# A change to a kernel

A Trainium2 kernel in Tile. Each change is traced through the code before it is run; then its result is given, and at the end why.

## The inputs

From the reference program:

~~~python
D_MODEL = 1024
BATCH = 1
SEQ = 2048
DEPTH = 1
MLSTM_HEADS = 4
MLSTM_HEAD_DIM = 128
MLSTM_WIDTH = MLSTM_HEADS * MLSTM_HEAD_DIM
MLSTM_CHUNK = 128
N_GATES = 4 * MLSTM_HEADS
MLA_HEADS = 4
QK_NOPE = 128
QK_ROPE = 64
V_HEAD = 128
Q_LORA = 256
KV_LORA = 128
MLA_WIDTH = MLA_HEADS * V_HEAD
Q_BLOCK = 128
ROPE_THETA = 10000.0
D_MIX = MLSTM_WIDTH + MLA_WIDTH
OFF_Q = 0
OFF_K = OFF_Q + MLSTM_WIDTH
OFF_V = OFF_K + MLSTM_WIDTH
OFF_O = OFF_V + MLSTM_WIDTH
OFF_G = OFF_O + MLSTM_WIDTH
OFF_CQ = OFF_G + N_GATES
OFF_CKV = OFF_CQ + Q_LORA
OFF_KR = OFF_CKV + KV_LORA
IN_COLS = OFF_KR + QK_ROPE
D_FF = 2816
CONV_WIDTH = 3
PLE_DIM = 256
EPS = 1e-6
kernel_name = 'hybrid_mlstm_mla_convffn_block'
_drawn_inputs = setup_inputs
def setup_inputs(seed: int = 0) -> dict:
    key = jax.random.key(seed)
    ks = jax.random.split(key, 24)
    f32 = jnp.float32
    def nrm(k, shape, scale):
        return jax.random.normal(k, shape, f32) * scale
    def gain(k, shape):
        return 1.0 + 0.02 * jax.random.normal(k, shape, f32)
    gate_i = nrm(ks[4], (DEPTH, 2, MLSTM_HEADS), 0.1)
    gate_f = jnp.linspace(3.0, 6.0, MLSTM_HEADS, dtype=f32) + nrm(ks[5], (DEPTH, 2, MLSTM_HEADS), 0.1)
    b_gates = jnp.stack([gate_i, gate_f], axis=2).reshape(DEPTH, N_GATES)
    return {
        'x': nrm(ks[0], (BATCH, SEQ, D_MODEL), 1.0),
        'p': nrm(ks[1], (DEPTH, BATCH, SEQ, PLE_DIM), 1.0),
        'ln_mix_g': gain(ks[2], (DEPTH, D_MODEL)),
        'w_in': nrm(ks[3], (DEPTH, D_MODEL, IN_COLS), D_MODEL ** -0.5),
        'b_gates': b_gates,
        'conv_qk_w': nrm(ks[6], (DEPTH, CONV_WIDTH, 2 * MLSTM_WIDTH), CONV_WIDTH ** -0.5),
        'conv_qk_b': nrm(ks[7], (DEPTH, 2 * MLSTM_WIDTH), 0.02),
        'mlstm_norm_g': gain(ks[8], (DEPTH, MLSTM_WIDTH)),
        'q_norm_g': gain(ks[9], (DEPTH, Q_LORA)),
        'w_uq': nrm(ks[10], (DEPTH, Q_LORA, MLA_HEADS * (QK_NOPE + QK_ROPE)), Q_LORA ** -0.5),
        'kv_norm_g': gain(ks[11], (DEPTH, KV_LORA)),
        'w_ukv': nrm(ks[12], (DEPTH, KV_LORA, MLA_HEADS * (QK_NOPE + V_HEAD)), KV_LORA ** -0.5),
        'w_out': nrm(ks[13], (DEPTH, D_MIX, D_MODEL), D_MIX ** -0.5),
        'ln_ffn_g': gain(ks[14], (DEPTH, D_MODEL)),
        'w_up': nrm(ks[15], (DEPTH, D_MODEL, 2 * D_FF), D_MODEL ** -0.5),
        'conv_ffn_w': nrm(ks[16], (DEPTH, CONV_WIDTH, 2 * D_FF), CONV_WIDTH ** -0.5),
        'conv_ffn_b': nrm(ks[17], (DEPTH, 2 * D_FF), 0.02),
        'w_down': nrm(ks[18], (DEPTH, D_FF, D_MODEL), D_FF ** -0.5),
        'ple_norm_g': gain(ks[19], (DEPTH, D_MODEL)),
        'w_ple_gate': nrm(ks[20], (DEPTH, D_MODEL, D_MODEL), D_MODEL ** -0.5),
        'w_ple_proj': nrm(ks[21], (DEPTH, PLE_DIM, D_MODEL), PLE_DIM ** -0.5),
        'ple_post_g': gain(ks[22], (DEPTH, D_MODEL)),
        'final_g': gain(ks[23], (D_MODEL,)),
    }
def setup_inputs(seed=0):
    import zlib
    import numpy as np
    out = dict(_drawn_inputs(seed))
    spreads = {}
    factors = {'ln_mix_g': 4.211,
     'conv_qk_b': 64.0,
     'mlstm_norm_g': 31.963,
     'q_norm_g': 8.0,
     'kv_norm_g': 8.0,
     'ln_ffn_g': 4.344,
     'conv_ffn_b': 4.432,
     'ple_norm_g': 64.0,
     'ple_post_g': 56.512,
     'final_g': 8.462}
    for name, (base, spread) in spreads.items():
        noise = np.random.default_rng([zlib.crc32(name.encode()), seed]).standard_normal(out[name].shape)
        drawn = base * np.exp(spread * noise) if base else spread * noise
        out[name] = __import__('jax').numpy.asarray(drawn.astype(out[name].dtype))
    for name, factor in factors.items():
        out[name] = (out[name] * factor).astype(out[name].dtype)
    return out
~~~

## The kernel

This version passes the check below. Parts that the changes do not touch are left out, as marked.

~~~python
from contextlib import ExitStack
import itertools
from itertools import chain
import concourse.bass as bass
import concourse.tile as tile
from concourse import mybir
from concourse.masks import make_identity
from concourse._compat import with_exitstack
F32 = mybir.dt.float32
F32R = mybir.dt.float32r
BF16 = mybir.dt.bfloat16
AF = mybir.ActivationFunctionType
# ... lines 13 to 16 left out
P = 128
S = 2048
D = 1024
KT = D // P
NT = S // P
NH = 4
# ... lines 23 to 32 left out
SB = 512
LAG_T, LAG_X, LAG_R = 1, 2, 2
# ... lines 35 to 37 left out
def pause(n):
    for _ in range(n):
        yield
def _f(ap):
    return ap.bitcast(F32)
def _rot(kind, idx):
    idx = list(idx)
    i = 0
    while True:
        yield f"{kind}{idx[i % len(idx)]}"
        i += 1
class Block:
    def __init__(self, ctx, tc, d):
# ... lines 51 to 53 left out
        self.pw = ctx.enter_context(tc.tile_pool(name="pw", bufs=1))
        self.cst = ctx.enter_context(tc.tile_pool(name="cst", bufs=1))
        self.sm1 = ctx.enter_context(tc.tile_pool(name="sm1", bufs=1))
        self.smp = ctx.enter_context(tc.tile_pool(name="smp", bufs=12))
        self.place = ctx.enter_context(tc.tile_pool(name="place", bufs=1))
# ... lines 59 to 65 left out
        self.qk_d = dt([NT, P, 8, P], F32, name="qk_d")
        self.v_d = dt([NT, P, 512], F32, name="v_d")
        self.o_d = dt([NT, P, 512], F32, name="o_d")
        self.rest_d = dt([P, 4, S], F32, name="rest_d")
# ... lines 70 to 72 left out
        self.wo_d = dt([NH, P, D], F32, name="wo_d")
        self.cb_d = dt([NT, P, NH, 129], F32, name="cb_d")
        self.kn_d = dt([NT, P, NH, P], F32, name="kn_d")
        self.row_d = dt([P, 2, P], F32, name="row_d")
        self.r_d = dt([S], F32, name="r_d")
        self.y_d = dt([NT, P, 8, P], F32, name="y_d")
        self.h1_d = dt([NT, P, D], F32, name="h1_d")
        self.x2_d = dt([P, KT, S], F32, name="x2_d")
        self.t_d = dt([2, 4, P, 4, 512], F32, name="t_d")
        self.s_d = dt([NC2, 2, P, D], F32, name="s_d")
        self.hid_d = dt([NC2, P, S], F32, name="hid_d")
        self.h2_d = dt([NT, P, D], F32, name="h2_d")
    def at(self, tag, shape, dt=F32, name=None):
        pool = {"x": self.px, "w": self.pw}.get(tag[0], self.place)
        return pool.tile(shape, dt, name=name or f"pl_{tag}", tag=tag)
# ... lines 88 to 116 left out
    def run(self, out):
        def pools(es, side, *names):
            for n, b in names:
                setattr(self, "p" + n, es.enter_context(self.tc.tile_pool(
                    name=n, bufs=b, space=PSUM, side=side, reuse_waits="tile")))
# ... lines 122 to 125 left out
        self.attend(chain(tail, self.mlstm()))
# ... lines 127 to 143 left out
    def in_proj(self):
# ... lines 145 to 147 left out
        wrot, rrot, trot, srot = _rot("w", range(9)), _rot("w", range(9, 13)), _rot("t", range(4)), _rot("s", range(3))
        w_in = d["w_in"][0].rearrange("(a b p) c -> a p b c", b=2, p=P)
        def load_w(c0, n, before=None):
            out, raws = [], []
            def load(k2):
                raw = self.at(next(rrot), [P, 2, 512], name="wraw")
                nc.sync.dma_start(raw[:, :, :n], w_in[k2, :, :, c0:c0 + n])
                raws.append(raw)
# ... lines 156 to 159 left out
            for k2 in range(KT // 2):
# ... lines 161 to 163 left out
                for b in range(2):
                    w = self.at(next(wrot), [P, 2, 512], F32R, "wsp")
                    self.split_g(raw[:, b, :n], gcol[:, 2 * k2 + b:2 * k2 + b + 1], w[:, 0, :n], w[:, 1, :n])
                    out.append(w)
            return out
        def nat(st, ws, n):
            ps = self.bank()
            c, o = st // 4, (st % 4) * P
            for kt in range(KT):
                f, k = divmod(kt, 4)
                self.mm3(ps[:, :n], xh[c][f][:, k, o:o + P], xl[c][f][:, k, o:o + P],
                         ws[kt][:, 0, :n], ws[kt][:, 1, :n], kt == 0, kt == KT - 1)
# ... lines 176 to 182 stand in the diff
            nc.scalar.activation(sq, x_t, AF.Square)
            ss = self.at("t7", [P, 4, P], name="x_ss")
            nc.vector.tensor_tensor(ss, sq[:, 0:4], sq[:, 4:8], op=ALU.add)
            nc.vector.tensor_tensor(ss[:, 0:2], ss[:, 0:2], ss[:, 2:4], op=ALU.add)
            ps = self.pml.tile([P, 4], F32, name="ssp", tag="ml")
            for i in range(2):
# ... lines 189 to 196 left out
        def rest(st):
# ... lines 198 to 204 left out
            sc = self.at(next(srot), [P, 6, 32], name="sc6")
            nc.sync.dma_start(sc[:, 0:2], d["rope"][st * P:(st + 1) * P])
            cos, sin, tt = sc[:, 0], sc[:, 1], sc[:, 2:6]
# ... lines 208 to 217 left out
            nc.vector.tensor_tensor(tt[:, 0, :], x1, cos, op=ALU.mult)
            nc.vector.tensor_tensor(tt[:, 1, :], x2, sin, op=ALU.mult)
            nc.vector.tensor_tensor(tt[:, 2, :], x2, cos, op=ALU.mult)
            nc.vector.tensor_tensor(tt[:, 3, :], x1, sin, op=ALU.mult)
            nc.vector.tensor_tensor(nn[:, 384:416], tt[:, 0, :], tt[:, 1, :], op=ALU.subtract)
            nc.vector.tensor_tensor(nn[:, 416:448], tt[:, 2, :], tt[:, 3, :], op=ALU.add)
            nc.vector.tensor_copy(nn[:, 448:512], nn[:, 384:448])
            return nn
        def turn_rest(st, nn):
            pt = self.ppv.tile([P, 4, P], F32, name="rtp", tag="pv")
            for j in range(4):
# ... lines 229 to 235 stand in the diff
        ones = self.cst.tile([P, 4], F32, name="ones")
        nc.vector.memset(ones, 1.0)
        nq, xq = {}, {}
        def turn_in(st):
            x_t = xq.pop(st)
            split_x(st, x_t)
# ... lines 242 to 245 left out
        for st in range(NT + LAG_X):
# ... lines 247 to 251 left out
                self.row_bcast(gn[:, 256:384], d["kv_norm_g"][0], 128)
                bg = self.row_bcast(self.cst.tile([P, 16], F32, name="bg"), d["b_gates"][0], 16)
            if 1 <= st < NT:
                turn_in(st)
            if 0 <= st - LAG_X < NT:
                nq[st - LAG_X] = rest(st - LAG_X)
# ... lines 258 to 263 stand in the diff
            if st < LAG_R:
                turn_rest(NT - LAG_R + st, nq.pop(NT - LAG_R + st))
# ... lines 266 to 271 stand in the diff
            ps = nat(st, ws, 512)
            t = self.at(next(trot), [P, 512], name="vo")
# ... lines 274 to 279 stand in the diff
        pc = self.tbank([P, 32])
        nc.tensor.transpose(pc, cw, self.ident[:32, :32])
# ... lines 282 to 288 stand in the diff
            nc.sync.dma_start(raw, d["w_in"][0, :, j * P:(j + 1) * P].rearrange("(k p) c -> p k c", p=P))
            out = []
            for f in range(2):
                w = self.at(next(wrot), [P, 4, 2, P], F32R, "wqk")
                for k in range(4):
                    kt = 4 * f + k
                    self.split_g(raw[:, kt], gcol[:, kt:kt + 1], w[:, k, 0], w[:, k, 1])
                out.append(w)
            return out
# ... lines 298 to 304 stand in the diff
        def block(j, c, bank):
            ws, h = wqk[j], c // 2
            if (j, h) not in us:
                u = us[j, h] = self.at(next(urot), [P, H + 2], name="u")
                e = h * (H + 1)
                nc.vector.memset(u[:, e:e + 1], 0.0)
            ps = bank()
            for kt in range(KT):
                f, k = divmod(kt, 4)
                self.mm3(ps, ws[f][:, k, 0], ws[f][:, k, 1], xh[c][f][:, k, :], xl[c][f][:, k, :],
                         kt == 0, kt == KT - 1)
                if kt % 2 and kt < KT - 1:
                    pump()
            o = (c % 2) * 512
            nc.vector.tensor_tensor(us[j, h][:, 1 + o:513 + o], ps, rrow[h][:, o:o + 512], op=ALU.mult)
            if c in (1, 2) and (j, 1 - h) in us:
                u = us[j, 0], us[j, 1]
                nc.vector.tensor_copy(u[1][:, 0:1], u[0][:, H:H + 1])
# ... lines 323 to 336 stand in the diff
            for j in range(6):
                wqk[j + 1] = load_qk(j + 1)
                for c in range(4):
                    block(j, c, self.bank)
                    if c:
                        conv(j, c - 1)
                conv(j, 3)
# ... lines 344 to 346 left out
            for _ in side:
                pass
# ... lines 349 to 351 left out
            conv(6, 3)
# ... lines 353 to 356 left out
            conv(6, 2)
            conv(7, 3)
            att = self.attend_begin()
            next(att)
            vals = [self.load_kv(2 + i, w) for i, w in enumerate(("w5", "w7"))]
            block(6, 0, self.bank)
            conv(6, 1)
# ... lines 364 to 378 stand in the diff
        self.ng = getattr(self, "ng", -1) + 1
        pool, tag = ((self.ptr, "tr"), (self.ppv, "pv"), (self.ptr, "tr"), (self.pml, "ml"))[self.ng % 4]
        return pool.tile(shape or [P, 512], F32, name=name, tag=tag)
    def load_kr(self):
        raws = []
        for c in range(2):
            raws.append(self.at(("w5", "w7")[c], [P, 1024], name="krr"))
            self.nc.sync.dma_start(raws[c], self.rest_d[:, 3, c * 1024:(c + 1) * 1024])
        return raws
    def split_kr(self, raws):
        self.kr2, self.krl = [self.at(f"x{14 + i}", [P, S], F32R, f"kr{i}") for i in range(2)]
        for c in range(4):
            sl = slice(c * 512, (c + 1) * 512)
            self.split(raws[c // 2][:, (c % 2) * 512:(c % 2) * 512 + 512], self.kr2[:, sl], self.krl[:, sl])
    def load_kv(self, i, place):
        raw = self.at(place, [P, 1024], name="kvr")
        hs = slice((i % 2) * 1024, (i % 2) * 1024 + 1024)
        self.nc.sync.dma_start(raw, self.vv_d.rearrange("p k c -> p (k c)")[:, hs] if i // 2 else self.rest_d[:, 2, hs])
        return raw
    def split_kv(self, raws, quarters):
        for i in quarters:
# ... lines 400 to 407 left out
            for e in range(2):
                sl = slice((i % 2) * 1024 + e * 512, (i % 2) * 1024 + e * 512 + 512)
                self.split(raws[i % 2][:, e * 512:e * 512 + 512], hi[:, sl], lo[:, sl])
    def absorb(self):
        nc, d = self.nc, self.d
        mm = nc.tensor.matmul
        uq = self.at("w3", [P, NH, 256], name="uqt")
        nc.sync.dma_start(uq, d["w_uq_turned"])
        uk, uv = [self.at(("t4", "t5")[i], [P, NH, P], name="ukvt") for i in range(2)]
        for i, t in enumerate((uk, uv)):
            nc.sync.dma_start(t, d["w_ukv_turned"][:, i])
        self.wqr = []
        for kt in range(2):
            r = self.at(("w13", "w4")[kt], [P, 768], name="wqr")
            nc.sync.dma_start(r, d["w_uq"][0, kt * P:(kt + 1) * P, :])
            self.wqr.append(r)
        def load(h):
            r = self.at("w8", [P, D], name="wor")
# ... lines 426 to 432 stand in the diff
                mm(ps[:, h], uq[:, h, kt * P:(kt + 1) * P], uk[:, h], start=True, stop=True)
            nc.scalar.copy(self.wqr[kt].rearrange("p (h c) -> p h c", h=NH)[:, :, 0:P], ps)
            yield
        for h in range(NH):
            wh, wl = [self.at(t, [P, D], F32R, "woa") for t in ("w5", "w7")]
            self.split(raw, wh, wl)
            if h + 1 < NH:
                raw = load(h + 1)
            us = self.at(f"s{h % 2}", [P, 2, P], F32R, "uvs")
            self.split(uv[:, h], us[:, 0], us[:, 1])
            yield from pause(2)
            for hf in range(2):
# ... lines 445 to 453 stand in the diff
        wq = []
        for kt in range(2):
            w = [self.at(("w3", "w5", "w7", "w2")[2 * kt + i], [P, 768], F32R, "wq") for i in range(2)]
            self.split(self.wqr[kt], w[0], w[1])
            wq.append(w)
        rw = lambda kt, i: wq[kt][i].rearrange("p (h c) -> p h c", h=NH)[:, :, P:192]
        def load(c):
            raw = self.at("t4", [P, 2, 256], name="qraw")
            nc.sync.dma_start(raw, self.rest_d[:, 0:2, c * 256:(c + 1) * 256])
            return raw
        raw = load(0)
        for _ in range(3):
            yield
        for c in range(8):
            sl = slice(c * 256, (c + 1) * 256)
# ... lines 469 to 479 left out
            for t in range(2):
                ts = slice(t * P, (t + 1) * P)
                ps = self.gbank([P, NH, 64], "qpr")
                for kt in range(2):
                    self.mm3(ps, ch[:, kt, ts], cl[:, kt, ts], rw(kt, 0), rw(kt, 1), kt == 0, kt == 1)
# ... lines 485 to 487 left out
                tt = self.at("t5", [P, 4, NH, 32], name="qtt")
                ro = self.at("s2", [P, NH, 64], name="qro")
                sr = self.at("t6", [P, NH, P], name="qsr")
                nc.vector.tensor_tensor(tt[:, 0], x1, cos, op=ALU.mult)
                nc.vector.tensor_tensor(tt[:, 1], x2, sin, op=ALU.mult)
                nc.vector.tensor_tensor(tt[:, 2], x2, cos, op=ALU.mult)
                nc.vector.tensor_tensor(tt[:, 3], x1, sin, op=ALU.mult)
                nc.vector.tensor_tensor(ro[:, :, 0:32], tt[:, 0], tt[:, 1], op=ALU.subtract)
                nc.vector.tensor_tensor(ro[:, :, 32:64], tt[:, 2], tt[:, 3], op=ALU.add)
# ... lines 497 to 500 left out
                for i in range(2):
                    h = 2 * t + i
                    ws = slice(h * 192, h * 192 + P)
# ... lines 504 to 512 left out
                so = so2[:, t]
                nc.scalar.copy(so.bitcast(F32R), p2)
                nc.sync.dma_start(self.q_d[:, c, :, 1, ts].rearrange("h p t -> p h t"), so)
            nc.sync.dma_start(self.q_d[:, c, :, 0, :].rearrange("h p t -> p h t"), o)
    def gates(self):
        nc = self.nc
# ... lines 519 to 526 stand in the diff
        V = nc.vector
        pbank = lambda: self.pml.tile([P, P], F32, name="gps", tag="ml")
        def flip(dst, src):
            V.tensor_copy(dst[0:64], src[0:64])
            V.tensor_copy(dst[64:128], src[64:128, ::-1])
# ... lines 532 to 538 stand in the diff
            flip(o, pt)
            return o
        zero, sel, selt = tl(), tl(), tl()
        V.memset(zero, 0.0)
        V.memset(sel, 0.0)
        cm = self.sm1.tile([P, 16], F32, name="cm")
# ... lines 545 to 547 left out
        gi = yield from to_units(0)
        gf = yield from to_units(1)
# ... lines 550 to 564 left out
        V.tensor_scalar(lf, gf, 0.0, None, op0=ALU.min)
        V.scalar_tensor_tensor(lf, pl, -2.0, lf, op0=ALU.mult, op1=ALU.add)
        g, b, m = tl(), tl(), tl()
        V.tensor_tensor_scan(g, zero, lf, 0.0, op0=ALU.add, op1=ALU.add)
        V.tensor_tensor(b, gi, g, op=ALU.subtract)
        V.tensor_tensor_scan(m, b, b, -3.0e38, op0=ALU.max, op1=ALU.max)
# ... lines 571 to 577 stand in the diff
        V.tensor_copy(rr, pt)
        ms = self.sm1.tile([P, 17], F32, name="ms")
        V.memset(ms[:, 0:1], 0.0)
# ... lines 581 to 587 stand in the diff
        V.tensor_tensor(mg[:, 0], pt, cm, op=ALU.mult)
        V.tensor_reduce(mp, mg[:, 0], axis=AX.X, op=ALU.add)
        pt = pbank()
        nc.tensor.transpose(pt, o, self.ident)
        V.tensor_copy(cols["b"], pt)
        mu, it, em, wl = tl(), tl(), tl(), tl()
        V.tensor_scalar(mu, m, mp, None, op0=ALU.max)
        V.tensor_scalar(nml, mu[:, P - 1:P], -1.0, None, op0=ALU.mult)
        nc.scalar.activation(it, mu, AF.Exp, bias=mp, scale=-1.0)
        V.tensor_tensor(em, g, mu, op=ALU.add)
        nc.scalar.activation(em, em, AF.Exp, scale=-1.0)
        nc.scalar.activation(wl, b, AF.Exp, bias=nml)
        nc.scalar.activation(so, mp, AF.Exp, bias=nml)
        for i, t in enumerate((mu, it)):
# ... lines 602 to 618 stand in the diff
    def mlstm(self):
        nc = self.nc
        mm = nc.tensor.matmul
        hc = lambda n, r, j: self.cols[n].rearrange("p (r c h) -> p r c h", r=2, h=NH)[:, r, j]
        mbank = lambda s: self.pml.tile(s, F32, name="mb", tag="ml")
        def load_v(c):
# ... lines 625 to 633 left out
        def state(r, j, kk, v1, old, new):
            kn, kw = kk[:, 0], kk[:, 1]
            nc.vector.scalar_tensor_tensor(kw, kn, KSCALE, hc("w", r, j).unsqueeze(2).broadcast_to([P, NH, P]),
                                           op0=ALU.mult, op1=ALU.mult)
            yield from pause(3)
            for hp in range(2):
# ... lines 640 to 648 left out
                yield from pause(2)
# ... lines 650 to 652 left out
        def load_k(c):
            kT = self.at(f"w{5 + c % 2}", [P, NH, P], name="kTb")
            nc.sync.dma_start(kT, self.qk_d[c, :, 4:8, :])
            return kT, load_v(c)
        nxt = load_k(NT - 1)
        yield from pause(5)
        for c in range(NT - 1, 0, -1):
# ... lines 660 to 666 stand in the diff
            nc.sync.dma_start(self.cb_d[c - 1], new)
            cb = new
        cf = self.at("t2", [P, NH, 129], name="cf")
        nc.vector.memset(cf, 0.0)
        for c in range(NT):
            qk = self.at(f"w{5 + c % 2}", [P, 8, P], name="qk")
            nc.sync.dma_start(qk, self.qk_d[c])
# ... lines 674 to 677 left out
            for r in range(2):
# ... lines 679 to 682 left out
                rows.append(rw)
            og = self.at("t6", [P, 512], name="og")
            nc.sync.dma_start(og, self.o_d[c])
            if c < NT - 1:
                kk = self.at("w12", [P, 2, NH, P], name="kk")
                if c == 0:
                    turn_k(kk[:, 0], qk[:, 4:8, :])
                else:
                    nc.sync.dma_start(kk[:, 0], self.kn_d[c])
# ... lines 692 to 709 left out
            yield from pause(4)
            cst = [cf, cb]
            den = self.stat(8, "den").rearrange("p (r h) -> p r h", r=2)
            hy = self.at("w11", [P, 2, NH, P], name="hy")
            hh = hy[:, 0]
            for r in range(2):
                j = c if r == 0 else NT - 1 - c
                for hp in range(2):
# ... lines 718 to 722 left out
                    hs = slice(hp * 2, hp * 2 + 2)
# ... lines 724 to 734 left out
                    yield from pause(3)
            if c < NT - 1:
                cn = self.at(f"t{2 + (c + 1) % 2}", [P, NH, 129], name="cf")
                yield from state(0, c, kk, v1, cf, cn)
                cf = cn
            ssq = self.stat(4, "dsq")
            for h in range(NH):
                nc.scalar.activation(hy[:, 1, h, :], hh[:, h, :], AF.Square, accum_out=ssq[:, h:h + 1])
            r4 = self.rsq(ssq, NH, 1.0 / P)
            for h in range(NH):
                nc.vector.scalar_tensor_tensor(hh[:, h, :], hh[:, h, :], r4[:, h:h + 1], og[:, h * P:(h + 1) * P],
                                               op0=ALU.mult, op1=ALU.mult)
            yield from pause(4)
            pt = mbank([P, NH, P])
# ... lines 749 to 755 stand in the diff
        mm = nc.tensor.matmul
        prot, kh, kl, qv = _rot("w", (2, 1, 0)), self.kh, self.kl, {}
        rsums = self.gt.rearrange("p a b -> p (a b)")
        def load_q(h, pr):
            q = self.at(f"w{4 - pr % 2}", [P, 4, 256], F32R, "q_t")
            nc.sync.dma_start(_f(q[:, 2:4]), self.q_d[h, pr])
            qv[h, pr] = q
        def split_q(h, pr):
            q = qv[h, pr]
            self.split(_f(q[:, 2]), q[:, 0], q[:, 1])
        class Tile:
            pass
        def score_bank(s, kb):
# ... lines 769 to 771 left out
            ks = slice(kb * 512, (kb + 1) * 512)
# ... lines 773 to 779 left out
            s.banks.append(ps)
# ... lines 781 to 790 left out
        def expo(s, kb):
            if kb % 2 == 0:
                s.pe = self.at(next(prot), [P, 2, 512], name="pe")
            nc.scalar.activation(s.pe[:, kb % 2], s.banks[kb], AF.Exp, bias=s.nm, scale=ASCALE,
                                 accum_out=s.rs[:, kb:kb + 1])
            s.p.append(s.pe[:, kb % 2])
# ... lines 797 to 815 left out
    def attend(self, side):
# ... lines 817 to 820 left out
        ptrot = chain(itertools.islice(_rot("x", (8, 9, 4, 5, 6, 7, 0, 1, 2, 3)), 100), _rot("x", (8, 9, 4, 5, 6, 7)))
        class Tile:
            pass
        def transp(s, kb, pts):
            o = (s.qt % 2) * P
            if s.qt % 2 == 0:
                pts.append(self.at(next(ptrot), [P, 2, 4, 256], F32R, "pt"))
# ... lines 828 to 831 left out
        def pv(w, half):
            h, pr, pts = w.h, w.pr, w.pts
            if half == 0:
                w.ps = self.ppv.tile([P, 256], F32, name="ppv", tag="pv")
            vh, vl = self.vh, self.vl
            for kb in (2 * half, 2 * half + 1):
                for j in range(4):
                    kt = kb * 4 + j
                    ks = slice(kt * P, (kt + 1) * P)
                    self.mm3(w.ps, vh[:, ks], vl[:, ks], pts[kb][:, 0, j, :], pts[kb][:, 1, j, :],
                             kt == 0, kt == NT - 1)
            if half == 1:
# ... lines 844 to 850 stand in the diff
        due = [0.0]
        def pump():
            due[0] += rate
            if due[0] >= 1:
                next(side, None)
                due[0] -= 1
        rsums = self.gt.rearrange("p a b -> p (a b)")
        def sums(half):
            pt = self.tbank([NH * 8, P])
            nc.tensor.transpose(pt, rsums[:, half * NH * 8:(half + 1) * NH * 8], self.ident)
            o = self.at("u2", [NH * 8, P], name="ri")
            nc.scalar.copy(o, pt)
            nc.sync.dma_start(self.ri_d[half * 8:half * 8 + 8].rearrange("c h t -> (c h) t"), o)
        cur, self.wo = self.first, []
        pts, pend = [], None
        for i, (h, qt) in enumerate(seq):
# ... lines 867 to 877 left out
            if nxt is None:
                self.ps0 = self.pml.tile([P, 512], F32, name="wo0", tag="ml")
                self.out_mm(self.ps0, self.y0, range(4), slice(0, 512))
            for op in order:
# ... lines 882 to 893 left out
                elif op == "V" and qt % 2:
                    pend = Tile()
                    pend.h, pend.pr, pend.pts = h, qt // 2, pts
# ... lines 897 to 904 left out
        for _ in side:
            pass
# ... lines 907 to 912 left out
    def transpose_out(self, xn, otag, dst, two=True):
        nc = self.nc
        if two:
            pt = self.two([P, KT, P], "nt_p")
            pt = (pt[:, 0:4], pt[:, 4:8])
        else:
            pt = (self.tbank(), self.tbank())
        xo = self.at(otag, [P, KT, P], name="nt_o")
        for f in range(2):
            for j in range(4):
# ... lines 923 to 929 stand in the diff
        nc.sync.dma_start(raw, self.d["w_out"][0, k * P:(k + 1) * P, :] if k < 4 else self.wo_d[k - 4])
        w = self.at(f"x{k}", [P, 2, D], F32R, f"wo{k}")
        self.split(raw, w[:, 0], w[:, 1])
        self.wo.append(w)
    def load_y(self, c):
        yr = self.at(f"w{5 + c % 2}", [P, 8, P], name="yr")
        self.nc.sync.dma_start(yr, self.y_d[c])
        rb = self.row_bcast(self.at(f"u{c % 2}", [P, 512], name="rb"), self.ri_d[c].rearrange("h t -> (h t)"), 512)
        ya = yr[:, 4:8].rearrange("p h t -> p (h t)")
        self.nc.vector.tensor_tensor(ya, ya, rb, op=ALU.mult)
# ... lines 940 to 944 left out
        for f in range(2):
            ys.append(self.at(("w4", "w9")[f], [P, 2, 4, P], F32R, "yhl"))
            self.split(yr[:, 4 * f:4 * f + 4], ys[f][:, 0], ys[f][:, 1])
        return ys
    def out_mm(self, ps, y, ks, fs):
        for k in ks:
            w = self.wo[k]
            yk = y[k // 4][:, :, k % 4]
            self.mm3(ps, yk[:, 0], yk[:, 1], w[:, 0, fs], w[:, 1, fs], k == 0, k == KT - 1)
    def out_proj(self):
# ... lines 955 to 959 left out
        for k in range(4, KT):
# ... lines 961 to 964 left out
        self.orot = _rot("t", range(6))
        sums = self.sums(0)
        for c in range(NT):
# ... lines 968 to 973 left out
            if 9 <= c < 13:
                next(sums)
# ... lines 976 to 980 left out
            for hf in range(2):
                fs = slice(hf * 512, (hf + 1) * 512)
                begun = c == 0 and hf == 0
                ps = self.ps0 if begun else self.bank()
                self.out_mm(ps, y, range(4 if begun else 0, KT), fs)
                nc.vector.tensor_tensor(xt[:, fs], xt[:, fs], ps, op=ALU.add)
# ... lines 987 to 990 left out
            prev = (xt, "w11", self.x2_d[:, :, c * P:(c + 1) * P])
            y, xt = nxt
        self.pending = prev
    def load_taps(self):
        d = self.d
        self.cw = []
        for a in range(4):
# ... lines 998 to 1000 left out
            self.cw.append(cw)
    def ffn_taps(self):
        nc = self.nc
        nct = 2 * NC2
        self.taps = self.cst.tile([P, 4, nct], F32, name="fcw")
        self.edge = self.cst.tile([P, nct, 2], F32, name="edge")
        for a, cw in enumerate(self.cw):
            pc = self.tbank([P, nct])
            nc.tensor.transpose(pc, cw, self.ident[:nct, :nct])
            nc.vector.tensor_copy(self.taps[:, a, :], pc)
    OPX = {"B11": (8, 9), "T1": (12, 13), "T2": (14, 15), "B21": (0, 1), "T3": (2, 3), "T4": (4, 5), "B22": (6, 7)}
    PAIRS = (("w3", "w4"), ("x10",), ("w5", "w6"), ("x11",), ("w8", "w9"))
    def sums(self, b):
# ... lines 1014 to 1017 left out
        for k in range(4):
            r = []
            for i in range(4):
                kt, o = k + i // 2 * 4, t0 + i % 2 * SB
                r.append(self.at(f"t{i}", [P, SB], name="tsum"))
                nc.sync.dma_start(r[i], self.x2_d[:, kt, o:o + SB])
            b11, b12, b21, b22 = r
            tt = nc.vector.tensor_tensor
# ... lines 1026 to 1028 left out
            tt(b12, b12, b11, op=ALU.subtract)
            tt(b22, b22, b12, op=ALU.subtract)
            tt(b11, b22, b11, op=ALU.subtract)
            tt(b21, b21, b22, op=ALU.subtract)
# ... lines 1033 to 1039 left out
    def op_places(self, n):
        return [self.at(f"x{x}", [P, 4, SB], F32R, f"op{e}") for x, e in zip(self.OPX[n], "hl")]
    def load_op(self, b, n):
        hi, lo = self.xop[n] = self.op_places(n)
        for k in range(4):
            raw = self.at(next(self.orot), [P, SB], name="opr")
# ... lines 1046 to 1053 left out
    def up_load(self, i):
        nc = self.nc
        b, c = divmod(i, NC2)
        w = lambda half, k0, k1: self.d["w_up"][0, k0 * P:k1 * P, (half * NC2 + c) * P:(half * NC2 + c + 1) * P].rearrange(
# ... lines 1058 to 1060 left out
        if b == 0:
            g, v = [self.at(t, [P, KT, P], name="fwr") for t in tags[i % 2 * 2:i % 2 * 2 + 2]]
            nc.sync.dma_start(g, w(0, 0, KT))
            nc.sync.dma_start(v, w(1, 0, KT))
            self.raw[i] = g, v
            return
        g = self.at(tags[0], [P, KT, P], name="fwr")
        nc.sync.dma_start(g, w(0, 0, KT))
        v = self.at(tags[1], [P, 4, P], name="fwr")
        nc.sync.dma_start(v, w(1, 4, KT))
# ... lines 1071 to 1084 left out
    def up_prep(self, i):
# ... lines 1086 to 1093 left out
        d = self.at(("w2", "w10")[i % 2], [P, 2, SB], F32R, "fwd")
# ... lines 1095 to 1098 left out
        else:
            sv, sg = flat(raw[1]), g
            lo, hi = slice(0, SB), slice(SB, D)
            tt = nc.vector.tensor_tensor
            tt(sv[:, hi], sv[:, lo], sv[:, hi], op=ALU.add)
            tt(sv[:, lo], g[:, lo], sv[:, lo], op=ALU.subtract)
        ops["S3"], ops["S1"] = self.up_pair(sv)
        if not b:
            nc.sync.dma_start(self.s_d[c, 0], sv)
            tt(sg[:, lo], sv[:, hi], sg[:, lo], op=ALU.subtract)
            tt(sg[:, hi], sg[:, hi], sg[:, lo], op=ALU.subtract)
# ... lines 1110 to 1114 left out
    def up(self):
        nc = self.nc
        taps, edge = self.taps, self.edge
        tt = nc.vector.tensor_tensor
        T = slice(0, SB), slice(SB, 2 * SB)
        class Pair:
            pass
        def prod(out, w, x, more=False):
            wh, wl = w
            xh, xl = self.xop[x]
            for k in range(4):
                ks = slice(k * P, (k + 1) * P)
                self.mm3(out, wh[:, ks], wl[:, ks], xh[:, k], xl[:, k], not more and k == 0, k == 3, more)
        def load(b, n):
            for _ in self.load_op(b, n):
                pass
        def rest(s):
            prod(s.y, s.ops["A22"], "T4", True)
            tt(s.uv[:, 2:2 + SB], s.p1, s.y, op=ALU.add)
            prod(s.z, s.ops["S4"], "B22", True)
            tt(s.ug[:, 2 + SB:2 + 2 * SB], s.ug[:, 2 + SB:2 + 2 * SB], s.z, op=ALU.add)
        def conv(s):
            b, c = divmod(s.i, NC2)
            ts = []
            for half, u in enumerate((s.ug, s.uv)):
                ct = half * NC2 + c
                if b:
# ... lines 1142 to 1148 stand in the diff
                                                   op0=ALU.mult, op1=ALU.add)
                nc.scalar.copy(edge[:, ct], u[:, 2 * SB:2 * SB + 2])
# ... lines 1151 to 1161 stand in the diff
                self.pend_o = self.at(otag, [P, KT, P], name="nt_o")
            pt = s.spare.rearrange("p (k t) -> p k t", t=P)
            for j in range(4):
                kt = f * 4 + j
                nc.tensor.transpose(pt[:, j, :], xn[:, kt * P:(kt + 1) * P], self.ident)
            nc.scalar.copy(self.pend_o[:, f * 4:f * 4 + 4], pt)
            if f:
                nc.sync.dma_start(dst, self.pend_o)
        prev, n = None, 2 * NC2
        sums = self.sums(1)
        for i in range(n):
# ... lines 1173 to 1177 left out
            x, s.y, s.z, s.spare = xy[:, 0], xy[:, 1], zs[:, 0], zs[:, 1]
            prod(x, s.ops["A11"], "B11")
            s.p1 = self.at(f"t{6 + i % 2}", [P, SB], name="p1")
            nc.scalar.copy(s.p1, x)
            if first:
                load(0, "B21")
# ... lines 1184 to 1189 stand in the diff
                turn(s, 1)
            if prev:
                rest(prev)
            if i == NC2:
# ... lines 1194 to 1199 stand in the diff
                load(0, "T3")
            if last:
                load(1, "T2")
            if i + 1 < n:
                self.up_prep(i + 1)
            if i + 2 < n:
# ... lines 1206 to 1212 left out
            if prev:
                conv(prev)
            prod(s.y, s.ops["S3"], "T3", True)
            s.uv = self.at("u2", [P, 2 * SB + 2], name="uv")
            tt(s.uv[:, 2 + SB:2 + 2 * SB], s.p1, s.y, op=ALU.add)
            tt(s.uv[:, 2 + SB:2 + 2 * SB], s.uv[:, 2 + SB:2 + 2 * SB], s.z, op=ALU.add)
            if first:
                load(0, "T4")
                load(0, "B22")
            if last:
                load(1, "T3")
# ... lines 1224 to 1231 stand in the diff
        e = self.cst.tile([P, 2, nct], F32, name="elast")
        self.hl = self.cst.tile([P, NC2], F32, name="hlast")
        tt(e[:, 0], edge[:, :, 0], taps[:, 0], op=ALU.mult)
        tt(e[:, 1], edge[:, :, 1], taps[:, 1], op=ALU.mult)
        tt(e[:, 0], e[:, 0], taps[:, 3], op=ALU.add)
        tt(e[:, 0], e[:, 0], e[:, 1], op=ALU.add)
        nc.scalar.activation(e[:, 1, 0:NC2], e[:, 0, 0:NC2], AF.Silu)
# ... lines 1239 to 1245 stand in the diff
            w = self.at(next(self.wdrot), [P, 2, D], F32R, "fw")
            self.split(raw, w[:, 0], w[:, 1])
            return w
        return load_w
    def down(self, out):
        nc, d = self.nc, self.d
        nb = S // SB
        load_w, hrot = self.wdown, _rot("w", (12, 2, 3))
        def load_hid(b, j):
            raw = self.at(next(hrot), [P, 2, SB], name="hraw")
            m = SB - 1 if b == nb - 1 else SB
            nc.sync.dma_start(raw[:, :, :m], self.hid_d[2 * j:2 * j + 2, :, b * SB:b * SB + m].rearrange("c p t -> p c t"))
# ... lines 1258 to 1265 left out
        for j in range(NC2 // 2):
            hid.append(load_hid(0, j))
        for b in range(nb):
            last = b == nb - 1
            if last:
                ple = self.ple(out)
                next(ple)
                self.wdrot = _rot("x", (13, 10, 11))
            acc = [self.two([P, D], "facc") for _ in range(SB // P)]
            h1s = []
            for c in range(NC2):
                if c == NC2 // 2:
                    for t, tag in enumerate(("w6", "w8", "w7", "w9")):
                        h1s.append(self.at(tag, [P, D], name="fh1"))
                        nc.sync.dma_start(h1s[t], self.h1_d[b * (SB // P) + t])
                w = self.wd0[c] if b == 0 and c < 2 else load_w(c)
                if last and 11 <= c < 21:
                    next(ple)
                h = hid[c // 2][:, :, c % 2]
                for t in range(SB // P):
                    ts = slice(t * P, (t + 1) * P)
                    for hf in range(2):
                        fs = slice(hf * 512, (hf + 1) * 512)
                        self.mm3(acc[t][:, fs], h[:, 0, ts], h[:, 1, ts], w[:, 0, fs], w[:, 1, fs], c == 0, c == NC2 - 1)
                if c % 2 and not last:
                    nxt.append(load_hid(b + 1, c // 2))
# ... lines 1292 to 1296 left out
        for _ in ple:
            pass
    def ple(self, out):
        nc, d = self.nc, self.d
        def load_w(src, k, place):
            raw = self.at(next(self.rrot), [P, D], name="pwr")
# ... lines 1303 to 1312 left out
        def norm_x(st):
            h2 = self.at(("w13", "w5", "w11")[st % 3], [P, D], name="h2")
            nc.sync.dma_start(h2, self.h2_d[st])
            ssq = self.stat(1, "nt_s")
            nc.scalar.activation(self.at("t6", [P, D], BF16, "junk"), h2, AF.Square, accum_out=ssq)
# ... lines 1318 to 1321 left out
        def turn_x(st, xn):
            x = self.at(f"x{14 + st % 2}", [P, 2, D], F32R, "x3s")
            pt = self.two([P, KT, P], "nt_p")
# ... lines 1325 to 1328 left out
            for f in range(2):
                fs = slice(f * 512, f * 512 + 512)
                self.split(pt[:, f * 4:f * 4 + 4].rearrange("p k t -> p (k t)"), x[:, 0, fs], x[:, 1, fs])
# ... lines 1332 to 1340 left out
        for k in range(2):
            wpj.append(load_w(d["w_ple_proj"][0], k, self.HID[k]))
            yield
        for k in range(KT):
            wg.append(load_w(d["w_ple_gate"][0], k, self.HID[2 + k]))
            yield
        for st in range(NT):
            e = st % 2
            h2 = h2n.pop(st)
            pj = self.at(("w6", "w7")[e], [P, D], name="pj")
            ps = self.two([P, D], "pjp")
            for hf in range(2):
                fs = slice(hf * 512, (hf + 1) * 512)
                for k in range(2):
                    self.mm3(ps[:, fs], ph[:, 0, k], ph[:, 1, k], wpj[k][:, 0, fs], wpj[k][:, 1, fs], k == 0, k == 1)
# ... lines 1356 to 1366 left out
            for i in range(len(cuts) - 1):
                fs = slice(cuts[i], cuts[i + 1])
                ps = self.two([P, cuts[i + 1] - cuts[i]], "pgp")
                for k in range(KT):
                    ks = slice(k * P, (k + 1) * P)
                    self.mm3(ps, x[:, 0, ks], x[:, 1, ks], wg[k][:, 0, fs], wg[k][:, 1, fs], k == 0, k == KT - 1)
                nc.scalar.activation(gt[:, fs], ps, AF.Sigmoid)
                nc.vector.tensor_tensor(pj[:, fs], pj[:, fs], gt[:, fs], op=ALU.mult)
                nc.vector.tensor_tensor(h2[:, fs], h2[:, fs], pj[:, fs], op=ALU.add)
                nc.scalar.activation(gt[:, fs], h2[:, fs], AF.Square, accum_out=s2[:, i:i + 1])
                nc.vector.tensor_tensor(h2[:, fs], h2[:, fs], gfin[:, fs], op=ALU.mult)
# ... lines 1378 to 1397 left out
def kernel(**inputs):
# ... lines 1399 to 1401 left out
    from concourse.bass_utils import run_bass_kernel_spmd as _run
# ... lines 1403 to 1411 left out
    src["g_turned"] = _np.ascontiguousarray(src.pop("ln_mix_g")[0].reshape(KT, P).T)
    src["x_turned"], src["p_turned"] = turned(src["x"][0]), turned(src.pop("p")[0, 0])
# ... lines 1414 to 1421 left out
~~~

## The check

Each version is built for the chip and then run in the instruction-level simulator with its race detector on. The run must end, and the outputs must be finite and agree with the reference within bounds. A version can fail by a data race, a semaphore race, a deadlock, NaN or inf, wrong values, a read of memory that it has not written, or a refusal by the build. The simulator fills memory that was never written with NaN and refuses most reads of bytes that still belong to an earlier tile. Tile gives a tile its slot at its first write; tiles of one tag take their slots in the order in which the code first writes them, while other ready work may be reordered; a deadlock over slots is found when the kernel is built. The race detector takes semaphore waits and drains, with what follows from them, as order. Queue order serves between TensorE's matmuls and transposes, except in the row-tile case below; on another engine it does not order a compute instruction's write after an earlier compute instruction's read, whatever the distance. It also counts as data races, when nothing orders them, two engines on one PSUM bank and 32-partition quadrant, reads included; two matmuls from different row tiles of one tiling mode into one bank and quadrant; and two Pool instructions in which different Q7 cores both read or both write the same 16 partitions, the cores being counted from each operand's start partition. A wait on an engine's compute instruction covers its earlier compute instructions. Most reads of SBUF or PSUM bytes last written under another tensor's name are refused, padding included.

## Change 1, to the kernel above

~~~diff
--- before.py
+++ after.py
@@ -176,7 +176,9 @@
             return ps
         def load_x(st):
             t = self.at(next(rrot), [P, KT, P], name="x_t")
-            nc.sync.dma_start(t, d["x_turned"][:, :, st * P:(st + 1) * P])
+            for f in range(1 if st else 2):
+                fs = slice(0, KT) if st else slice(4 * f, 4 * f + 4)
+                nc.sync.dma_start(t[:, fs], d["x_turned"][:, fs, st * P:(st + 1) * P])
             return t
         def ssq_x(st, x_t):
             sq = self.at("w13", [P, KT, P], name="x_sq")
@@ -229,7 +231,7 @@
                 nc.tensor.transpose(pt[:, j, :], nn[:, j * P:(j + 1) * P], self.ident)
             rt = self.at(f"u{st % 2}", [P, 4, P], name="rt")
             nc.scalar.copy(rt, pt)
-            nc.sync.dma_start(self.rest_d[:, :, st * P:(st + 1) * P], rt)
+            nc.scalar.dma_start(self.rest_d[:, :, st * P:(st + 1) * P], rt)
         gcol = self.cst.tile([P, KT], F32, name="gcol")
         nc.sync.dma_start(gcol, d["g_turned"])
         rcol = self.cst.tile([P, NT], F32, name="rcol")
@@ -258,6 +260,7 @@
             if 0 <= st - LAG_X - LAG_R < NT:
                 turn_rest(st - LAG_X - LAG_R, nq.pop(st - LAG_X - LAG_R))
         nc.sync.dma_start(self.r_d.rearrange("(t p) -> p t", p=P), rcol)
+        gates = self.gates()
         ws = load_w(OFF_V, 512)
         for st in range(NT):
             ps = nat(st, ws, 512)
@@ -266,6 +269,8 @@
             t = self.at(next(trot), [P, 512], name="vo")
             nc.vector.tensor_scalar(t, ps, rcol[:, st:st + 1], None, op0=ALU.mult)
             nc.sync.dma_start(self.v_d[st], t)
+            if st >= LAG_R:
+                next(gates, None)
         ws = load_w(OFF_O, 512)
         go = self.row_bcast(self.at("t6", [P, 512], name="go"), d["mlstm_norm_g"][0], 512)
         for st in range(NT):
@@ -274,6 +279,9 @@
             nc.scalar.activation(t, ps, AF.Sigmoid, scale=rcol[:, st:st + 1])
             nc.vector.tensor_tensor(t, t, go, op=ALU.mult)
             nc.sync.dma_start(self.o_d[st], t)
+            next(gates, None)
+        for _ in gates:
+            pass
         cw = self.at("w13", [32, P], name="cw")
         nc.sync.dma_start(cw[0:24], d["conv_qk_w"][0].rearrange("t (j p) -> (t j) p", p=P))
         nc.sync.dma_start(cw[24:32], d["conv_qk_b"][0].rearrange("(j p) -> j p", p=P))
@@ -282,7 +290,7 @@
         cwt = self.cst.tile([P, 4, 8], F32, name="cwt")
         nc.vector.tensor_copy(cwt.rearrange("p a b -> p (a b)"), pc)
         H = S // 2
-        side = chain(self.absorb(), self.gates(), self.q_up())
+        side = chain(self.absorb(), self.q_up())
         urot, wrot = _rot("u", (0, 1, 2)), _rot("w", (6, 9, 10, 11))
         def load_qk(j):
             raw = self.at("w12", [P, KT, P], name="wraw")
@@ -298,7 +306,7 @@
         rrow = [self.row_bcast(self.at(f"w{i}", [P, H], name="rrow"), self.r_d[i * H:(i + 1) * H], H) for i in range(2)]
         due = [0.0]
         def pump():
-            due[0] += 1.26
+            due[0] += 0.96
             while due[0] >= 1:
                 next(side, None)
                 due[0] -= 1
@@ -323,14 +331,18 @@
                 nc.vector.tensor_copy(u[0][:, H + 1:H + 2], u[1][:, 1:2])
             pump()
         def conv(j, c):
+            silu(j, c, taps(j, c))
+        def taps(j, c):
             t = self.at(next(trot), [P, 512], name="ct")
             uu, o = us[j, c // 2], (c % 2) * 512
             nc.scalar.activation(t, uu[:, o:o + 512], AF.Identity, bias=cwt[:, 3, j:j + 1], scale=cwt[:, 0, j:j + 1])
             for tap in (1, 2):
                 nc.vector.scalar_tensor_tensor(t, uu[:, o + tap:o + tap + 512], cwt[:, tap, j:j + 1], t,
                                                op0=ALU.mult, op1=ALU.add)
+            return t
+        def silu(j, c, t):
             nc.scalar.activation(t, t, AF.Silu)
-            nc.sync.dma_start(self.qk_d[4 * c:4 * c + 4, :, j, :].rearrange("c p t -> p c t"),
+            nc.scalar.dma_start(self.qk_d[4 * c:4 * c + 4, :, j, :].rearrange("c p t -> p c t"),
                               t.rearrange("p (c t) -> p c t", t=P))
         us, wqk = {}, {0: load_qk(0)}
         with self.tc.manual_schedule(engines={mybir.EngineType.PE}):
@@ -364,15 +376,18 @@
             conv(6, 0)
             next(att)
             block(7, 1, self.gbank)
-            conv(7, 2)
             next(att)
             block(7, 0, self.gbank)
-            conv(7, 1)
-            conv(7, 0)
         def tail():
             for i in range(2):
                 self.split_kv(vals, (2 + i,))
                 yield
+            ts = []
+            for c in (2, 1, 0):
+                ts.append(taps(7, c))
+                yield
+            for c, t in zip((2, 1, 0), ts):
+                silu(7, c, t)
             yield from pause(6)
         return tail()
     def gbank(self, shape=None, name="gb"):
@@ -426,7 +441,7 @@
             nc.sync.dma_start(r, d["w_out"][0, 512 + h * P:512 + (h + 1) * P, :])
             return r
         raw = load(0)
-        yield from pause(3)
+        yield from pause(5)
         for kt in range(2):
             ps = self.gbank([P, NH, P])
             for h in range(NH):
@@ -445,9 +460,9 @@
                 fs = slice(hf * 512, hf * 512 + 512)
                 ps = self.gbank()
                 self.mm3(ps, us[:, 0], us[:, 1], wh[:, fs], wl[:, fs], True, True)
-                o = self.at(f"t{6 + hf}", [P, 512], name="woo")
+                o = self.at(("t6", "w2")[hf], [P, 512], name="woo")
                 nc.scalar.copy(o, ps)
-                nc.sync.dma_start(self.wo_d[h, :, fs], o)
+                nc.scalar.dma_start(self.wo_d[h, :, fs], o)
             yield
     def q_up(self):
         nc, d = self.nc, self.d
@@ -519,8 +534,8 @@
         gt = self.gt.rearrange("p (r f h) c -> p r f h c", r=2, f=2)
         call = self.at("t7", [P, 4, P], name="cols")
         self.cols = cols = {n: call[:, i] for i, n in enumerate("bwes")}
-        mem = [self.at(f"w{i}", [P, 8, P], name="gtmp") for i in (5, 7, 8)]
-        mem.append(self.at("t6", [P, 4, P], name="gtm6"))
+        mem = [self.at(f"u{i}", [P, 8, P], name="gtmp") for i in range(3)]
+        mem.append(self.at("t4", [P, 4, P], name="gtm4"))
         slots = iter([m[:, i] for m in mem for i in range(m.shape[1])])
         tl = lambda: next(slots)
         col = lambda n: self.sm1.tile([P, 1], F32, name=n)
@@ -532,7 +547,7 @@
         def to_units(f):
             g = tl()
             V.tensor_copy(g.rearrange("p (r c h) -> p r h c", r=2, h=4), gt[:, :, f])
-            yield from pause(2)
+            yield
             pt = pbank()
             nc.tensor.transpose(pt, g, self.ident)
             o = tl()
@@ -571,7 +586,7 @@
         mg = self.sm1.tile([P, 2, 16], F32, name="mg")
         V.tensor_scalar(mg[:, 0], cm, m[:, P - 1:P], None, op0=ALU.mult)
         V.tensor_scalar(mg[:, 1], cm, g[:, P - 1:P], None, op0=ALU.mult)
-        yield from pause(8)
+        yield
         pt = self.pml.tile([P, 2, 16], F32, name="gps", tag="ml")
         nc.tensor.matmul(pt, sel, mg, start=True, stop=True)
         rr = self.sm1.tile([P, 2, 16], F32, name="rr")
@@ -581,7 +596,7 @@
         V.tensor_tensor_scan(ms[:, 1:17], rr[:, 0, :], rr[:, 1, :], 0.0, op0=ALU.max, op1=ALU.add)
         o = tl()
         flip(o, b)
-        yield from pause(3)
+        yield
         pt = self.pml.tile([P, 16], F32, name="gps", tag="ml")
         nc.tensor.matmul(pt, selt, ms[:, 0:16], start=True, stop=True)
         mp, nml, so = col("mp"), col("nml"), col("so")
@@ -602,17 +617,17 @@
             o = tl()
             flip(o, t)
             nc.sync.dma_start(self.row_d[:, i], o)
-        yield from pause(6)
+        yield
         for n, t in (("w", wl), ("e", em)):
             o = tl()
             flip(o, t)
-            yield from pause(2)
+            yield
             pt = pbank()
             nc.tensor.transpose(pt, o, self.ident)
             V.tensor_copy(cols[n], pt)
         sb = tl()
         V.tensor_copy(sb, so.broadcast_to([P, P]))
-        yield from pause(2)
+        yield
         pt = pbank()
         nc.tensor.transpose(pt, sb, self.ident)
         V.tensor_copy(cols["s"], pt)
@@ -660,7 +675,7 @@
             kT, v1 = nxt if c == NT - 1 else load_k(c)
             kk = self.at(("w9", "w12")[c % 2], [P, 2, NH, P], name="kk")
             turn_k(kk[:, 0], kT)
-            nc.sync.dma_start(self.kn_d[c], kk[:, 0])
+            nc.scalar.dma_start(self.kn_d[c], kk[:, 0])
             yield
             new = self.at(f"t{4 + (c - 1) % 2}", [P, NH, 129], name="cb")
             yield from state(1, NT - 1 - c, kk, v1, cb, new)
@@ -749,7 +764,7 @@
             for h in range(NH):
                 nc.tensor.transpose(pt[:, h, :], hh[:, h, :], self.ident)
             nc.scalar.copy(hy[:, 1], pt)
-            nc.sync.dma_start(self.y_d[c, :, 0:4, :], hy[:, 1])
+            nc.scalar.dma_start(self.y_d[c, :, 0:4, :], hy[:, 1])
             yield
     def attend_begin(self):
         nc = self.nc
@@ -844,7 +859,7 @@
                 rb = self.at(f"s{pr % 3}", [P, 2, P], name="ya")
                 nc.scalar.copy(rb, w.ps.rearrange("p (a t) -> p a t", a=2))
                 for i in range(2):
-                    nc.sync.dma_start(self.y_d[2 * pr + i, :, 4 + h, :], rb[:, i])
+                    nc.scalar.dma_start(self.y_d[2 * pr + i, :, 4 + h, :], rb[:, i])
         seq = [(h, qt) for h in range(NH) for qt in range(NT)]
         order = "s0 E1 . s1 E2 . . t0 . s2 . E3 . t1 . s3 . . X e0 t2 . . t3 V . .".split()
         rate = SIDE / (len(seq) * order.count("."))
@@ -923,7 +938,7 @@
                 kt = f * 4 + j
                 nc.tensor.transpose(pt[f][:, j, :], xn[:, kt * P:(kt + 1) * P], self.ident)
             nc.scalar.copy(xo[:, f * 4:f * 4 + 4], pt[f])
-        nc.sync.dma_start(dst, xo)
+        nc.scalar.dma_start(dst, xo)
     def load_wo(self, k):
         nc = self.nc
         raw = self.at("w13" if k < 4 else ("w13", "w12")[k % 2], [P, D], name="wor")
@@ -1142,7 +1157,7 @@
                     nc.vector.tensor_copy(u[:, 0:2], edge[:, ct])
                 else:
                     nc.vector.memset(u[:, 0:2], 0.0)
-                t = self.at(("w7", "w11")[half], [P, 2 * SB], name="fgv")
+                t = self.at(("w7", "w11")[half ^ s.i % 2], [P, 2 * SB], name="fgv")
                 nc.scalar.activation(t, u[:, 0:2 * SB], AF.Identity, bias=taps[:, 3, ct:ct + 1], scale=taps[:, 0, ct:ct + 1])
                 for tap in (1, 2):
                     nc.vector.scalar_tensor_tensor(t, u[:, tap:tap + 2 * SB], taps[:, tap, ct:ct + 1], t,
@@ -1151,11 +1166,11 @@
                 if half == 0:
                     nc.scalar.activation(t, t, AF.Silu)
                 ts.append(t)
-            tt(ts[1], ts[1], ts[0], op=ALU.mult)
+            tt(ts[0], ts[1], ts[0], op=ALU.mult)
             if b:
-                nc.sync.dma_start(self.hid_d[c, :, 2 * SB - 1:4 * SB - 1], ts[1])
+                nc.sync.dma_start(self.hid_d[c, :, 2 * SB - 1:4 * SB - 1], ts[0])
             else:
-                nc.sync.dma_start(self.hid_d[c, :, 0:2 * SB - 1], ts[1][:, 1:])
+                nc.sync.dma_start(self.hid_d[c, :, 0:2 * SB - 1], ts[0][:, 1:])
         def turn(s, f):
             xn, otag, dst = self.pending
             if f == 0:
@@ -1184,6 +1199,9 @@
             if last:
                 load(1, "B11")
             prod(s.z, s.ops["S1"], "T1")
+            if i == n - 1:
+                self.wdown = self.down_weights()
+                self.wd0 = [self.wdown(0)]
             if last:
                 load(1, "T1")
             if i == 1:
@@ -1194,6 +1212,8 @@
                 load(1, "T4")
                 load(1, "B22")
             prod(s.y, s.ops["S2"], "T2")
+            if i == n - 1:
+                self.wd0.append(self.wdown(1))
             s.ug = self.at(f"u{i % 2}", [P, 2 * SB + 2], name="ug")
             tt(s.ug[:, 2 + SB:2 + 2 * SB], s.p1, s.y, op=ALU.add)
             if first:
@@ -1224,8 +1244,6 @@
             if c in (6, 9, 12, 15) and b == 0:
                 next(sums)
             prev = s
-        self.wdown = self.down_weights()
-        self.wd0 = [self.wdown(c) for c in range(2)]
         rest(prev)
         conv(prev)
         nct = 2 * NC2
@@ -1239,7 +1257,7 @@
         tt(self.hl, e[:, 1, 0:NC2], e[:, 0, NC2:nct], op=ALU.mult)
     HID = (8, 9, 12, 0, 1, 2, 3, 4, 5, 6, 7)
     def down_weights(self):
-        self.wdrot, self.rrot = _rot("x", (14, 15, 13, 10, 11)), _rot("w", (0, 1))
+        self.wdrot, self.rrot = _rot("x", (13, 14, 15, 10, 11)), _rot("w", (0, 1))
         def load_w(c):
             raw = self.at(next(self.rrot), [P, D], name="fwr")
             self.nc.sync.dma_start(raw, self.d["w_down"][0, c * P:(c + 1) * P, :])
~~~

### Trace

1. Hunks in order.
   - `load_x`: the tile for st 0 is filled by two DMAs.
   - `turn_rest`, `silu`, `wo_d`, `kn_d`, both `y_d` stores and `transpose_out`: stores move from `nc.sync` to `nc.scalar`.
   - `gates` leaves the `side` chain. It is stepped in the V and O loops, then drained. Its scratch moves from w5, w7, w8, t6 to u0, u1, u2, t4, and its pauses shrink.
   - `pump`: step 1.26 becomes 0.96.
   - `conv` is split into `taps` and `silu`; convs (7,2), (7,1), (7,0) move into `tail`.
   - `absorb`: pause 3 becomes 5; output tile t7 becomes w2.
   - FFN `conv`: w7 and w11 swap by parity, and the product goes to `ts[0]`.
   - `down_weights` and two weight loads move into iteration n-1; `wdrot` starts 13, 14, 15.

2. `load_x`. For st=0, f=0 gives `slice(0, 4)` and f=1 gives `slice(4, 8)`, so all eight k planes are written. For st>0 one trip uses `slice(0, KT)`. The destination and source slices are both [P, 4, 128] or [P, 8, 128]. No byte of the tile stays unwritten.

3. Stores on the ACT queue. Could the DMA read `rt` before `nc.scalar.copy(rt, pt)` has landed, both being issued from ACT? Queue order would not be enough, but the kernel writes no semaphores here: the dependency follows from tile accesses, and a DMA is tracked apart from the engine that issues it. The Trainium skill (DMA: Bandwidth & Descriptors) states that DMAs issued from ACT are HWDGE, as from SP. No moved store casts, accumulates or touches PSUM: `rt`, `t`, `o`, `kk[:, 0]`, `hy[:, 1]`, `rb[:, i]` and `xo` are SBUF tiles and the targets are DRAM tiles. Row counts are 128 partitions, far from a descriptor limit. The reads back (`rest_d`, `qk_d`, `kn_d`, `y_d`) depend on the stores through the DRAM tiles, whichever queue issues them. That closes.

4. Where `gates` begins. `gates = self.gates()` executes no body line. The first `next(gates, None)` runs at st=2 of the V loop. The inputs in `self.gt` come from the earlier loop over `range(NT + LAG_X)` = 18 trips, whose last `rest` is `rest(15)` at st=17. The lines writing `gt` are left out, but all `rest` calls lie before this point.

5. Do u0 and u1 clash with `rt`? `turn_rest(st)` uses `u{st % 2}`. The last two calls are at V-loop st=0 (tile 14, u0) and st=1 (tile 15, u1). The guard `if st >= LAG_R` admits `gates` from st=2, so both `rt` tiles are written in code before the gate scratch claims the slots. The slot is freed when the `rest_d` store has read it. The next users of u are `us` tiles from `block`, emitted after `for _ in gates: pass`. No u claim is interleaved.

6. Sizes and t4. Scratch is 3*8+4 = 28 slots of [P, 128], as before. A u slot takes 4096 bytes against an existing `u` of 1026*4 = 4104. t4 needs 2048, the same as `ukvt`. `trot` in this phase is t0 to t3, `go` is t6, and `cols` is t7, so scratch in t4 meets none of them. `absorb` claims t4 only after the drain.

7. `cols` in t7 now lives from the V loop until `mlstm`. Who else writes t7 in between? The old `absorb` wrote `t{6 + hf}`, which for hf=1 is t7 and would wait on `cols`, held until attention. The change writes `("t6", "w2")[hf]`. Is w2 free? `rrow` holds w0 and w1, `wqk` takes w6, 9, 10, 11, raws take w12, and `absorb` holds w3, w13, w4, w8, w5, w7. `wq` in `q_up` uses w2 after `absorb` ends in the chain. `q_up` already ran with `cols` alive in t7 before the change, since `gates` preceded it there. t6 in `absorb` follows the last read of `go`. The suspected slot cycle does not exist.

8. PSUM and PE order for `gates`. Its tiles come from `self.pml` tag "ml", one bank or more per tile, each read by VectorE after its transpose or matmul. They now lie outside the `manual_schedule` of PE, where their place among independent PE work is not fixed; inside it, the remaining generators keep code order. The body of `bank()` is left out, but each gate tile is read out in lines right after its write, so no tile stays open across a yield.

9. `pump` at 0.96. For the printed loop: Four calls per block over 24 blocks give 96 calls and about 92 steps. Whatever is unfinished is emitted by `for _ in side: pass`. Only position changes.

10. The moved convs. `taps(7, 2)` reads `us[7, 1]` columns 0 to 513, and `taps(7, 0)` reads `us[7, 0]`. `block(7, 1)` has c=1, so both halo copies run there; `block(7, 0)` fills the last quarter before `tail` is built. `taps(7, 1)` reads o=512, to column 1025: 512+2+512 = 1026 bounds it. Three `t` tiles live at once come from a four-tag rotation, so none is overtaken by its own successor. `zip((2, 1, 0), ts)` pairs each tile with its own c.

11. Could something in attention claim u or t0 to t3 while these are held? The printed attention lines use w, x and s tags; `ri` in u2 belongs to `sums(half)`, whose call lines are left out. `mlstm` claims t tags, but it is chained after `tail`. Its `load_k(NT - 1)` reads `qk_d[15]`, planes 4 to 7, stored by the earlier conv(4,3), conv(5,3), conv(6,3) and conv(7,3); c=0 reads come after all silu stores in code. The tail grows from 8 yields to 11. Attention ends with `for _ in side: pass`, so a delay of three steps loses nothing. SIDE and the point where `y0` is loaded are left out; `y_d[0]` is written at the first forward step of `mlstm`, well before its end.

12. FFN `conv`. `half ^ s.i % 2` binds as `half ^ (s.i % 2)`. i=0: w7 then w11. i=1: w11 then w7. i=43: w11 then w7. At i=1 the w11 tile waits for the i=0 product, which reads `ts[1]`; w7 waits for the DMA of `ts[0]`. Neither depends on later work. `pend_o` in w11 is stored by `turn(s, 1)`, ahead of the first `conv(prev)` in code if that is at i=1, as the preceding `if i == 1:` shows. The product writes over its own second input exactly aligned, and the store slice `[:, 1:]` has the same 1023 elements.

13. The early weights. n=44, so the new block runs at i=43. `T1` is in x12, x13; `prod(s.z, s.ops["S1"], "T1")` is its last reader, and `wdown(0)` after it takes x13. `T2` is in x14, x15; `prod(s.y, s.ops["S2"], "T2")` is its last reader, and `wdown(1)` after it takes x14. With the old order 14, 15, 13 the first load would have claimed x14 before T2 was read, a cycle; the reorder removes it. Later `rest` reads only T4 (x4, x5) and B22 (x6, x7), and T3 is x2, x3.

14. Raws go to w0 and w1. `tags` is left out in `up_load`, but at i=43 no `up_prep` or `up_load` follows (`i + 1 < n` fails), so raw weights are consumed. `self.wd0` has two entries in order, used for c=0 and 1; c=2 takes x15, also free. x10 and x11 come at c=3 and 4, after `up` has ended.

15. Weighing. No hunk shows an unwritten read, an illegal operand or a slot cycle. The riskiest new access is the claim of x13 and x14 inside the last trip, closed by placing each after the final `prod` of T1 and T2; next is `cols` held in t7, closed by the w2 choice. What remains is left-out users of u and t tags during `tail`. The forecast is that the version passes.

Verdict before the run: it passes the check (chance of passing: 86 in 100).

### Result

The version passed the check. It also gave the right result on a Trainium2 chip.

## Why change 1 passed

A near version deadlocked:

~~~text
DeadlockException: Deadlock detected!
Tile u_3119 (needed by I-3120, InstMemset from kernel.py::317) is waiting for a slot of tag 'u2' of pool 'place' (bufs=1); all of that tag's slots are held by u_2731.
Tile qraw_2833 (needed by I-2834, InstDMACopy from kernel.py::476) is waiting for a slot of tag 't4' of pool 'place' (bufs=1); all of that tag's slots are held by qraw_2809.
Tile woo_2623 (needed by I-2624, InstTensorCopy from kernel.py::463) is waiting for a slot of tag 't7' of pool 'place' (bufs=1); all of that tag's slots are held by cols_1426.
[cut]
~~~

From that version to this one:

~~~diff
--- before.py
+++ after.py
@@ -270,5 +270,6 @@
             nc.vector.tensor_scalar(t, ps, rcol[:, st:st + 1], None, op0=ALU.mult)
             nc.sync.dma_start(self.v_d[st], t)
-            next(gates, None)
+            if st >= LAG_R:
+                next(gates, None)
         ws = load_w(OFF_O, 512)
         go = self.row_bcast(self.at("t6", [P, 512], name="go"), d["mlstm_norm_g"][0], 512)
@@ -460,5 +461,5 @@
                 ps = self.gbank()
                 self.mm3(ps, us[:, 0], us[:, 1], wh[:, fs], wl[:, fs], True, True)
-                o = self.at(f"t{6 + hf}", [P, 512], name="woo")
+                o = self.at(("t6", "w2")[hf], [P, 512], name="woo")
                 nc.scalar.copy(o, ps)
                 nc.scalar.dma_start(self.wo_d[h, :, fs], o)
~~~

The change keeps the gate results alive much longer: `call = self.at("t7", [P, 4, P], name="cols")` is now first written while the V loop runs, and `mlstm` reads it much later. Pool `place` has `bufs=1`, so any later first write to t7 must wait until `cols` is released after its last reader. The place most easily broken is therefore `absorb`, which runs after the gates and formerly claimed t7 through `f"t{6 + hf}"`.

The line that keeps it right is `o = self.at(("t6", "w2")[hf], [P, 512], name="woo")`. The near version still had the t7 form, and its message names exactly this: `woo_2623` is waiting for tag 't7', "held by cols_1426". The `u_3119` and `qraw_2833` lines are likely knock-on waits; the rest of the message is cut, so the full cycle is not shown.

The other differing line, `if st >= LAG_R:`, delays the gates past the last two `rt` tiles in u0 and u1. The printed part of the message shows no wait on those, so what its absence alone would do is not run.

The deciding rule, one slot per tag, for which the tag's next tile waits while an earlier one holds it, comes from the message and from `bufs=1` in the code. The pass on a chip is a separate reported result.

The trace in hindsight. Step 7 decided it: it named `cols` in t7, the old `woo` tag and the w2 replacement, which is the near version's printed wait. Step 9 counts right for the printed loop: "Four calls per block over 24 blocks give 96 calls and about 92 steps". The printed `block` pumps when `kt % 2 and kt < KT - 1`, so at kt 1, 3, 5, plus once at its end: four calls. `range(6)` with four c values gives the 24 blocks, and 96 times 0.96 is 92.16. Blocks of j = 6 and 7 call `pump()` as well, but those printed stand after `for _ in side: pass`, where the side is already drained. Step 13 calls the old `wdrot` order "a cycle"; the printed code shows only a wait, since the `prod` that reads T2 does not depend on that load, and that order was not run. Steps 8, 11 and 14 leaned on left-out bodies or calls (`bank`, attention's u and t users, `up_load` tags); the result settles those doubts for this version.

To carry over. When a generator is moved earlier so that its result tile lives longer, list every first write to that tile's tag between the new write and the last read, and check that none needs the slot in a one-buffer pool.
